# A change to a kernel

A Trainium2 kernel in raw Bass. Each change is traced through the code before it is run; then its result is given, and at the end why.

## The inputs

From the reference program:

~~~python
D_MODEL = 1024
BATCH = 1
SEQ = 256
DEPTH = 2
ROPE_THETA = 10000.0
MLA_HEADS = 8
MLA_NOPE_DIM = 64
MLA_ROPE_DIM = 32
MLA_V_DIM = 64
MLA_Q_RANK = 768
MLA_KV_RANK = 256
Q_BLOCK = 128
NSA_HEADS = 8
NSA_GROUPS = 2
NSA_HEADS_PER_GROUP = NSA_HEADS // NSA_GROUPS
NSA_HEAD_DIM = 64
CMP_BLOCK = 32
CMP_STRIDE = 16
CMP_HIDDEN = 2 * NSA_HEAD_DIM
SEL_BLOCK = 64
SEL_TOPN = 16
WINDOW = 512
NSA_Q_CHUNK = 64
FORCE_SCORE = 1e9
PEER_HEADS = 8
PEER_KEY_DIM = 128
PEER_N_KEYS = 128
PEER_N_EXPERTS = PEER_N_KEYS * PEER_N_KEYS
PEER_TOPK = 16
PEER_TOKEN_CHUNK = 128
DEEPNORM_ALPHA = (2 * DEPTH) ** 0.25
DEEPNORM_BETA = (8 * DEPTH) ** -0.25
LN_EPS = 1e-5
RMS_EPS = 1e-6
NEG_BIG = -1e30
MLA_MIX = MLA_HEADS * MLA_V_DIM
NSA_MIX = NSA_HEADS * NSA_HEAD_DIM
IN_WIDTHS = (MLA_Q_RANK, MLA_KV_RANK, MLA_ROPE_DIM, NSA_MIX,
             6 * NSA_GROUPS * NSA_HEAD_DIM, 3 * NSA_HEADS, 2 * D_MODEL)
IN_WIDTH = sum(IN_WIDTHS)
kernel_name = "hybrid_mla_nsa_peer_deepnorm"
~~~

The reference program's inputs, by name, type and shape:

~~~text
x: float32 [1, 256, 1024]
positions: int32 [1, 256]
ln_in_g: float32 [1024]
ln_in_b: float32 [1024]
w_in: float32 [2, 1024, 4408]
mla_q_norm: float32 [2, 768]
mla_w_uq: float32 [2, 768, 768]
mla_kv_norm: float32 [2, 256]
mla_w_ukv: float32 [2, 256, 1024]
nsa_cmp_k_pe: float32 [2, 32, 64]
nsa_cmp_k_w1: float32 [2, 2048, 128]
nsa_cmp_k_w2: float32 [2, 128, 64]
nsa_cmp_v_pe: float32 [2, 32, 64]
nsa_cmp_v_w1: float32 [2, 2048, 128]
nsa_cmp_v_w2: float32 [2, 128, 64]
w_branch_mla: float32 [2, 512, 1024]
w_branch_nsa: float32 [2, 512, 1024]
w_out: float32 [2, 1024, 1024]
ln1_g: float32 [2, 1024]
ln1_b: float32 [2, 1024]
peer_w_query: float32 [2, 1024, 1024]
peer_sub_keys: float32 [2, 8, 2, 128, 64]
peer_u: float32 [2, 16384, 1024]
peer_v: float32 [2, 16384, 1024]
ln2_g: float32 [2, 1024]
ln2_b: float32 [2, 1024]
~~~

## The kernel

This version passes the check below. Parts that the changes do not touch are left out, as marked.

~~~python
from contextlib import ExitStack
import numpy as np
import concourse.bass as bass
from concourse import mybir
F32 = mybir.dt.float32
F32R = mybir.dt.float32r
I32 = mybir.dt.int32
U32 = mybir.dt.uint32
BF16 = mybir.dt.bfloat16
ALU = mybir.AluOpType
ACT = mybir.ActivationFunctionType
AX = mybir.AxisListType
P = 128
SEQ, D, DEPTH = 256, 1024, 2
TT = SEQ // P
DK = D // P
HEADS = 8
NOPE, ROPE, VDIM = 64, 32, 64
# ... lines 19 to 24 left out
NKEYS, TOPK = 128, 16
# ... lines 26 to 44 left out
SLOTS = 4
# ... lines 46 to 53 left out
T_BR = T_MG + N_MG - 2
# ... lines 55 to 57 left out
FRONT = T_PQ + N_PQ
T_U = FRONT
T_V = T_U + NKEYS
# ... lines 61 to 64 left out
A_LAT, A_RMS, A_B, A_HID, A_KCVC, A_CS, A_ATT, A_BR, A_PQ, A_SCR, A_U, A_G = (
# ... lines 66 to 68 left out
O_USE = [A_ATT + ATT_ORDER.index(f"O{k}") for k in range(8)]
BR_USE = [A_ATT + ATT_ORDER.index("M0")] + [A_BR + c for c in range(N_BR - 1)]
MG_USE = [10, 11, 14, 15, 16, 18, 22, 23] + [A_ATT + ATT_ORDER.index(f"F{k}") for k in range(8)]
NACC = 222
R_RMS, R_HID, R_KCVC, R_CS, R_O, R_SCR, R_G = 0, 2, 4, 5, 7, 15, 23
# ... lines 74 to 79 stand in the diff
JB, TB = 4, 4
X_XT, X_CD, X_NQ, X_KT, X_Q, X_K, X_HT, X_PC, X_AT, X_XT2, X_PK = 0, 4, 6, 8, 10, 14, 18, 20, 24, 42, 44
NTR = 46
W_A, W_UQ, W_UKV, W_OUT, W_V = range(5)
NWIDE = 5
R_LAT, R_LN1, R_LN2 = TT, TT + 1, 2 * TT + 1
OPEN = 1
# ... lines 87 to 99 left out
def score_bank(acc, tr, wide, c, p):
    if c % 2 == 0:
        return wide[:, c // 2, 512 * p:512 * p + 512]
# ... lines 103 to 108 left out
    pass
FIRST = First(0)
def width_of(n):
# ... lines 112 to 117 stand in the diff
        self.apart = apart
    def link(self, ins):
        ins.then_inc(self.sem, 1)
# ... lines 121 to 133 left out
def build(nc, t, out):
    with ExitStack() as ctx:
        def sem(name):
            return ctx.enter_context(nc.semaphore(name))
        base = 16512
        def at(name, shape, dt, offset):
            return nc.alloc_sbuf_tensor_at(name, shape, dt, offset=base + offset)
        K = 1024
        big = at("big", [P, NKEYS // JB, SEQ // TB, JB, TB], F32, 0)
# ... lines 143 to 168 left out
        nqT = at("nqT", [P, HEADS // 2, SEQ], F32, 68 * K)
        nkT = at("nkT", [P, 4, SEQ], F32, 76 * K)
        cmpT = at("cmpT", [P, 4, SEQ], F32, 80 * K)
        blk = at("blk", [P, 2, 16, GROUPS * NCMP], F32, 84 * K)
        w1 = at("w1", [P, 2, 16, P], F32, 112 * K)
        gates = at("gates", [P, 16, SEQ], F32, 88 * K)
        sq = at("sq", [P, 8, SEQ], F32, 104 * K)
        nk_tok = at("nk_tok", [P, TT, 4, 2, HD], F32, 44 * K)
        sc = at("sc", [P, 2, 4, SEQ], F32, 104 * K)
        pT = at("pT", [P, 2, 2, 512], F32, 112 * K)
        hid_n = at("hid_n", [P, 2, P], F32, 104 * K)
        pcT = at("pcT", [16, HEADS, SEQ], F32, 120 * K)
# ... lines 181 to 188 stand in the diff
        w_lo = at("w_lo", [P, SLOTS, SEQ], F32R, o + 20 * K)
        raw = at("raw", [P, SLOTS, 1024], F32, o + 24 * K)
        lo = at("lo", [P, SLOTS, 1024], F32R, o + 24 * K)
        hi = at("hi", [P, SLOTS, 1024], F32R, o + 40 * K)
# ... lines 193 to 269 left out
        acc = ctx.enter_context(nc.psum_tensor("acc", [P, 2, 512], F32))
        tr = ctx.enter_context(nc.psum_tensor("tr", [P, 2, 512], F32))
        wide = ctx.enter_context(nc.psum_tensor("wide", [P, TT, 1024], F32))
# ... lines 273 to 276 left out
        slot_free = [sem(f"slot_free{s}") for s in range(SLOTS)]
        acc_ready = sem("acc_ready")
        acc_read = [sem("acc_read0"), sem("acc_read1")]
# ... lines 280 to 293 left out
        scores_copied = sem("scores_copied")
# ... lines 295 to 323 left out
        quarter_read = sem("quarter_read")
# ... lines 325 to 336 left out
        dve_step = sem("dve_step")
        route_step = sem("route_step")
        ln_step = sem("ln_step")
# ... lines 340 to 345 stand in the diff
        table_added = sem("table_added")
        gates_loaded = [sem(f"gates_loaded{s}") for s in range(SLOTS)]
        own_gates_loaded = sem("own_gates_loaded")
# ... lines 349 to 352 left out
        def _(sp):
            for free in slot_free:
# ... lines 355 to 361 left out
            def load(l, src, first, turns, skip=0, gated=False):
                with sp.Fori(0, turns) as q:
                    for s in range(SLOTS):
                        turn = l * TURNS + (q + first // SLOTS)
                        sp.wait_ge(slot_free[s], OPEN + turn)
# ... lines 367 to 369 left out
            def load_tile(l, n, src):
                s = n % SLOTS
                sp.wait_ge(slot_free[s], OPEN + l * TURNS + n // SLOTS)
                sp.dma_start(raw[:, s], src).then_inc(loaded[s], 16)
            def load_part(l, n, width):
                s = n % SLOTS
                sp.wait_ge(slot_free[s], OPEN + l * TURNS + n // SLOTS)
                sp.dma_start(raw[:, s, :width], t["front"][l, n, :, :width]).then_inc(loaded[s], 16)
            def load_past_own(l, first):
                for n in range(first, first + SLOTS):
                    if n == first + SLOTS - 1:
                        sp.wait_ge(slot_free[SLOTS - 1], OPEN + l * TURNS + n // SLOTS)
                        sp.sem_inc(loaded[SLOTS - 1], 16)
                    load_tile(l, n, t["front"][l, n])
            for l in range(DEPTH):
# ... lines 385 to 399 left out
                for c in range(N_BR):
                    n = T_BR + c
                    sp.wait_ge(slot_free[n % SLOTS], OPEN + l * TURNS + n // SLOTS)
# ... lines 403 to 429 left out
        def _(pool):
# ... lines 431 to 456 left out
            for l in range(DEPTH):
                pool.wait_ge(slot_free[SLOTS - 1], OPEN + l * TURNS)
# ... lines 459 to 461 left out
                def load_w1(q):
                    c, part = divmod(q, 4)
                    pool.dma_start(w1[:, c, 4 * part:4 * part + 4], t["cmp_w1"][l, :, c, 4 * part:4 * part + 4]).then_inc(w1_loaded, 16)
                for q, n in enumerate((T_A + 4, T_A + 6)):
                    pool.wait_ge(slot_free[n % SLOTS], OPEN + l * TURNS + n // SLOTS + 1)
                    load_w1(q)
                for first, chunks in ((0, range(1, 6)), (6, range(7, 8))):
                    for c in chunks:
                        pool.wait_ge(sq_done, l * N_LAT + c + 1)
                        nc.gpsimd.tensor_tensor(sq[:, first], sq[:, first], sq[:, c], ALU.add).then_inc(sq_sum, 1)
# ... lines 472 to 476 left out
                for q, n in ((6, T_B), (7, T_B + 2)):
                    pool.wait_ge(slot_free[n % SLOTS], OPEN + l * TURNS + n // SLOTS + 1)
# ... lines 479 to 487 left out
                for u in range(TABLED):
                    pool.wait_ge(spots_ready, l * TABLED + u + 1)
                    for k in range(TOPK):
                        pool.indirect_dma_start(table[l], bass.IndirectOffsetOnAxis(spots[:, u, k:k + 1], 0),
                                                picks[:, 2, 0, u * TOPK + k:u * TOPK + k + 1], None,
                                                compute_op=ALU.add).then_inc(table_added, 16)
# ... lines 494 to 500 left out
                pool.wait_ge(quarter_read, l + 1)
                pool.sem_inc(apart, 1)
                differences(FIRST, 1)
                pool.wait_ge(slot_free[(T_V - 1) % SLOTS], OPEN + l * TURNS + (T_V - 1) // SLOTS + 1)
# ... lines 505 to 507 left out
                with pool.Fori(1, NG // HOTS) as i:
# ... lines 509 to 511 left out
                def times_gates(first, last):
                    with pool.Fori(first, last) as i:
                        for e in range(SLOTS):
                            c = e + AHEAD
                            s = c % SLOTS
                            pool.wait_ge(gates_loaded[s], (l * (NKEYS // SLOTS - (s == SLOTS - 1)) + (i + (c // SLOTS + 1))) * 16)
                            part = big[:, i + c // JB, :NG, c % JB]
                            nc.gpsimd.tensor_tensor(part, part, gt[:, s].rearrange("p (g t) -> p g t", t=TB),
# ... lines 520 to 525 stand in the diff
                    pool.wait_ge(w_lo_done, l * NWHOLE + 48 + 28 * r)
                    pool.dma_start(ln_par[:, r], t["ln"][l * 2 + 2, r].partition_broadcast(P)).then_inc(ln_loaded, 16)
                times_gates(19, NKEYS // SLOTS - 1)
                pool.wait_ge(own_gates_loaded, (l + 1) * 16)
                own_part = big[:, NKEYS // JB - 1, :NG, JB - 1]
                nc.gpsimd.tensor_tensor(own_part, own_part, own_gt[:].rearrange("p (g t) -> p g t", t=TB),
# ... lines 532 to 535 left out
        def _(act):
            def split_hi(l, q, s, width=1024):
                act.wait_ge(loaded[s], (l * TURNS + q + 1) * 16)
                nc.scalar.activation(hi[:, s, :width], raw[:, s, :width], ACT.Identity).then_inc(hi_done, 1)
            def split_own_hi(l, nth):
                act.wait_ge(own_loaded, (l * 2 + nth + 1) * 16)
                nc.scalar.activation(own_hi[:], own_raw[:], ACT.Identity).then_inc(hi_done, 1)
# ... lines 543 to 547 left out
            def tile_used(l, q, s):
                act.wait_ge(slot_free[s], OPEN + l * TURNS + q + 1)
            def tr_copy(l, i, dst, src):
                act.wait_ge(tr_ready, l * NTR + i + 1)
                nc.scalar.activation(dst, src, ACT.Identity).then_inc(tr_read[i % 2], 1)
# ... lines 553 to 556 left out
            nc.scalar.activation(ident_r[:], ident[:], ACT.Identity).then_inc(masks_ready, 1)
            nc.scalar.activation(causal_r[:], causal[:], ACT.Identity).then_inc(masks_ready, 1)
            for l in range(DEPTH):
                warm_up(ACT.Gelu, l * 2 + 1)
                def transposed_hi(first, tt, dst):
                    for cg in range(2):
# ... lines 563 to 568 left out
                        nc.scalar.activation(dst(2 * tt + cg), src.rearrange("p (c t) -> p c t", c=4),
                                             ACT.Identity).then_inc(tr_hi, 1)
# ... lines 571 to 585 left out
                for c in range(N_LAT):
                    tile_used(l, (T_LAT + c) // SLOTS, (T_LAT + c) % SLOTS)
                    nc.scalar.activation(sq[:, c], acc[:, c % 2, :SEQ], ACT.Square).then_inc(sq_done, 1)
# ... lines 589 to 593 left out
                def gate_copy(c, split=True):
                    n, use = MG_TILE[c], MG_USE[c]
                    tile_used(l, n // SLOTS, n % SLOTS)
                    nc.scalar.activation(gates[:, c], acc[:, use % 2, :SEQ], ACT.Identity).then_inc(acc_read[use % 2], 1)
# ... lines 598 to 613 left out
                def heads_copy(i, part, width, bank, scale=1.0):
                    act.wait_ge(tr_ready, l * NTR + i + 1)
                    nc.scalar.activation(part, tr[:width, bank].rearrange("p (h t) -> p h t", h=4), ACT.Identity,
                                         scale=scale).then_inc(tr_read[bank], 1)
# ... lines 618 to 627 left out
                nc.scalar.activation(hid_n[:nb, 0], acc[:nb, A_HID % 2, :P], ACT.Gelu).then_inc(acc_read[A_HID % 2], 1)
                act.wait_ge(acc_ready, l * NREADY + R_HID + 2)
                nc.scalar.activation(hid_n[:nb, 1], wide[:nb, 1, :P], ACT.Gelu).then_inc(hid_ready, 1)
# ... lines 631 to 643 left out
                def copy_o(oi):
                    act.wait_ge(acc_ready, l * NREADY + R_O + oi + 1)
                    tt, i = divmod(oi, 4)
                    bank = O_USE[oi] % 2
                    nc.scalar.activation(oT_hi[:, i // 2, 2 * (i % 2):2 * (i % 2) + 2, tt * P:(tt + 1) * P],
                                         acc[:, bank, :256].rearrange("p (c t) -> p c t", c=2), ACT.Identity).then_inc(o_hi, 1)
# ... lines 650 to 670 left out
                for u in range(NU + 1):
                    if u == NU - 1:
                        for c in (N_MG - 2, N_MG - 1):
                            act.wait_ge(acc_read[MG_USE[c] % 2], OPEN + l * (NACC // 2) + MG_USE[c] // 2 + 1)
# ... lines 675 to 692 left out
                for q in range(4):
                    tile_step(l, T_BR + 4 + q)
                    act.wait_ge(mix_sum, l * 4 + q + 1)
                    nc.scalar.activation(xT_hi[:, 2 * q:2 * q + 2], mix[:, q % 2, 0].rearrange("p (f t) -> p f t", f=2),
                                         ACT.Identity).then_inc(mix_hi, 1)
# ... lines 698 to 702 left out
                warm_up(ACT.Gelu, l * 2 + 2)
                with act.Fori(0, N_PQ // SLOTS) as i:
                    for e in range(SLOTS):
                        tile_used(l, (i + (T_PQ + e) // SLOTS), (T_PQ + e) % SLOTS)
                        nc.scalar.activation(pqT[:, i * SLOTS + e], acc[:, e % 2, :SEQ],
                                             ACT.Identity).then_inc(acc_read[e % 2], 1)
                        split_hi(l, (i + (T_PQ + e + AHEAD) // SLOTS), (T_PQ + e + AHEAD) % SLOTS)
                for nth, c in enumerate(SCORE_ORDER):
                    act.wait_ge(acc_ready, l * NREADY + R_SCR + 2 * nth + 1)
                    ins = nc.scalar.activation(scr[:, 4 * c:4 * c + 4, 0:P],
                                               score_bank(acc, tr, wide, c, 0).rearrange("p (u n) -> p u n", u=4), ACT.Identity)
                    if c == 1:
# ... lines 715 to 720 stand in the diff
                    nc.scalar.activation(big[:, i * 2 + e // JB, :, e % JB], acc[:, e % 2, :SEQ].rearrange("p (g t) -> p g t", t=TB),
                                         ACT.Gelu).then_inc(acc_read[e % 2], 1)
                def after_gelu(i, e):
                    n = T_U + e + AHEAD
                    split_hi(l, (i * 2 + n // SLOTS), n % SLOTS)
                def unit_gates_exp(u):
                    act.wait_ge(route_step, route_base(l, u + 1))
                    part = picks[:, 2, 0, u * TOPK:(u + 1) * TOPK]
                    nc.scalar.activation(part, part, ACT.Exp, accum_out=usum[:, u:u + 1]).then_inc(unit_exp, 1)
# ... lines 730 to 743 stand in the diff
                    nc.scalar.activation(rows_i(i, e), rows_i(i, e), ACT.Abs).then_inc(distance_done, 1)
                def one_hot(i, e):
                    act.wait_ge(distance_done, l * NG + (i * HOTS + (e + 1)))
                    nc.scalar.activation(rows_i(i, e), rows_i(i, e), ACT.Relu, bias=ones[:, 0:1],
                                         scale=-1.0).then_inc(hot_i_ready, 1)
                for e in range(8):
                    if e == 7:
# ... lines 751 to 757 stand in the diff
                    if e < 7:
                        after_gelu(NKEYS // 8 - 1, e)
                one_hot(FIRST, 1)
# ... lines 761 to 764 left out
                with act.Fori(1, NG // HOTS - 1) as i:
# ... lines 766 to 771 left out
                def split_w_half_hi(j, tt):
                    g = slice(tt * NG, (tt + 1) * NG)
                    nc.scalar.activation(w_hi[:, j, tt * P:(tt + 1) * P].rearrange("p (g t) -> p g t", t=TB), big[:, 0, g, j],
                                         ACT.Identity).then_inc(w_half_hi, 1)
# ... lines 776 to 784 left out
                def split_w_hi(i, c, s):
                    act.wait_ge(gates_applied, l * NKEYS + (i * SLOTS + (c + 1)))
                    nc.scalar.activation(w_hi[:, s].rearrange("p (g t) -> p g t", t=TB), big[:, i + c // JB, :, c % JB],
                                         ACT.Identity).then_inc(w_hi_done, 1)
                for b in range(2):
                    act.wait_ge(acc_read[b], OPEN + l * (NACC // 2) + NACC // 2)
# ... lines 791 to 805 left out
                nc.scalar.activation(own_w_hi[:].rearrange("p (g t) -> p g t", t=TB), big[:, NKEYS // JB - 1, :, JB - 1],
                                     ACT.Identity).then_inc(w_hi_done, 1)
        @block.vector
        def _(dve):
            def split_lo(l, q, s):
                dve.wait_ge(hi_done, l * NT + q * SLOTS + s + 1)
                nc.vector.tensor_tensor(lo[:, s], raw[:, s], hi[:, s].bitcast(F32), ALU.subtract).then_inc(lo_done, 1)
            def split_lo_of(l, n):
# ... lines 814 to 817 left out
                else:
                    w = slice(0, width_of(n))
                    nc.vector.tensor_tensor(lo[:, s, w], raw[:, s, w], hi[:, s, w].bitcast(F32), ALU.subtract).then_inc(lo_done, 1)
# ... lines 821 to 825 left out
            def tile_used(l, q, s):
                dve.wait_ge(slot_free[s], OPEN + l * TURNS + q + 1)
# ... lines 828 to 835 left out
            def transposed_lo(layer, nth, g):
# ... lines 837 to 840 left out
                part = (slice(None), slice(4 * cg, 4 * cg + 4), slice(tt * P, (tt + 1) * P))
                nc.vector.tensor_tensor(xT_lo[part], src.rearrange("p (c t) -> p c t", c=4), xT_hi[part].bitcast(F32),
                                        ALU.subtract).then_inc(tr_read[cg] if narrow else wide_x_read, 1)
            def normalise(tt, nth, loads, chain, meanwhile=None):
                nc.vector.tensor_scalar(var[:, tt:tt + 1], mv[:, tt, 1:2], LN_EPS, None, ALU.add).then_inc(var_ready, 1)
# ... lines 846 to 851 left out
                for c in range(2):
                    half = slice(512 * c, 512 * c + 512)
                    nc.vector.scalar_tensor_tensor(out=xs[:, tt, half], in0=xs[:, tt, half], scalar=rstd[:, tt:tt + 1],
                                                   in1=ln_par[:, 1, half], op0=ALU.mult, op1=ALU.add).then_inc(x_ready, 1)
# ... lines 856 to 870 left out
            nc.vector.tensor_scalar(ones_b[:], iota[:], 0.0, 1.0, ALU.mult, ALU.add).then_inc(whole_ready, 1)
            for l in range(DEPTH):
# ... lines 873 to 891 left out
                if l == 0:
# ... lines 893 to 907 left out
                    nc.vector.tensor_scalar(ang[:, 1], ang[:, 1], -1.0, float(np.pi / 2), ALU.mult, ALU.add).then_inc(angles_ready, 1)
# ... lines 909 to 932 left out
                def sin_products(tt):
# ... lines 934 to 939 left out
                    nc.vector.tensor_copy(v_win[:, tt], wide[:, tt, ROT * HD:]).then_inc(wide_read[tt], 1)
# ... lines 941 to 948 left out
                for c in range(N_LAT):
                    dve.wait_ge(lat_hi, l * N_LAT + c + 1)
                    nc.vector.scalar_tensor_tensor(out=cq_lo[:, c], in0=acc[:, c % 2, :SEQ], scalar=lat_g[:, c:c + 1],
                                                   in1=cq_hi[:, c].bitcast(F32), op0=ALU.mult,
                                                   op1=ALU.subtract).then_inc(acc_read[c % 2], 1)
# ... lines 954 to 965 left out
                nc.vector.tensor_scalar(var[:, 0:TT], acc[:, 0, 0:TT], 1.0 / Q_RANK, RMS_EPS, ALU.mult,
                                        ALU.add).then_inc(acc_read[0], 1)
                dve.wait_ge(acc_ready, l * NREADY + R_RMS + 2)
                st.link(nc.vector.tensor_scalar(var[:, TT:2 * TT], acc[:, 1, 0:TT], 1.0 / KV_RANK, RMS_EPS, ALU.mult, ALU.add))
                nc.vector.tensor_copy(gsum[:, 0:TT], acc[:, 1, 0:TT]).then_inc(acc_read[1], 1)
# ... lines 971 to 1001 left out
                for tt in range(TT):
                    dve.wait_ge(wide_read[tt], OPEN + l * NWIDE + W_UQ + 1)
                    part = q_tok[:, tt, :, NOPE:]
# ... lines 1005 to 1018 left out
                for tt in range(TT):
                    dve.wait_ge(acc_read[tt], OPEN + l * (NACC // 2) + (A_B + tt) // 2 + 1)
# ... lines 1021 to 1031 left out
                nc.vector.tensor_copy(vc[:NCMP], acc[:NCMP, b, 64:64 + GROUPS * HD].rearrange(
                    "p (g d) -> p g d", g=GROUPS)).then_inc(acc_read[b], 1)
# ... lines 1034 to 1036 left out
                for tt in range(TT):
                    for par in range(2):
# ... lines 1039 to 1041 left out
                        if tt == TT - 1:
                            ins.then_inc(acc_read[par], 1)
                for par in range(2):
                    dve.wait_ge(acc_read[par], OPEN + l * (NACC // 2) + A_CS // 2 + 1)
# ... lines 1046 to 1085 left out
                def output_lo(oi):
                    tt, i = divmod(oi, 4)
                    bank = O_USE[oi] % 2
                    dve.wait_ge(o_hi, l * 8 + oi + 1)
                    part = (slice(None), i // 2, slice(2 * (i % 2), 2 * (i % 2) + 2), slice(tt * P, (tt + 1) * P))
                    nc.vector.tensor_tensor(oT_lo[part], acc[:, bank, :256].rearrange("p (c t) -> p c t", c=2),
                                            oT_hi[part].bitcast(F32), ALU.subtract).then_inc(acc_read[bank], O_STEPS[oi])
                def branch_out(c, dst):
# ... lines 1094 to 1097 left out
                    nc.vector.tensor_tensor(dst.rearrange("p (f t) -> p f t", f=2), acc[:, b].rearrange("p (f t) -> p f t", f=2),
                                            gates[:, 8 * e + 2 * q:8 * e + 2 * q + 2], ALU.mult).then_inc(acc_read[b], 1)
# ... lines 1100 to 1118 left out
                def mixed_lo(q):
                    dve.wait_ge(mix_hi, l * 4 + q + 1)
                    nc.vector.tensor_tensor(xT_lo[:, 2 * q:2 * q + 2], mix[:, q % 2, 0].rearrange("p (f t) -> p f t", f=2),
                                            xT_hi[:, 2 * q:2 * q + 2].bitcast(F32), ALU.subtract).then_inc(mixed_ready, 1)
                for q in range(4):
# ... lines 1124 to 1126 left out
                    for use in (BR_USE[q], BR_USE[4 + q]):
                        dve.wait_ge(acc_read[use % 2], OPEN + l * (NACC // 2) + use // 2 + 1)
                    nc.vector.tensor_tensor(mix[:, q % 2, 0], y_mla[:, q], mix[:, q % 2, 1], ALU.add).then_inc(mix_sum, 1)
# ... lines 1130 to 1133 left out
                def add_and_norm(nth, last_tile, use, request, loads, meanwhile=None, summed=None):
                    for tt in range(TT):
# ... lines 1136 to 1139 left out
                        nc.vector.scalar_tensor_tensor(out=xs[:, tt], in0=xs[:, tt], scalar=ALPHA, in1=wide[:, tt],
                                                       op0=ALU.mult, op1=ALU.add).then_inc(wide_read[tt], 1)
# ... lines 1142 to 1156 left out
                for nth, c in enumerate(SCORE_ORDER):
# ... lines 1158 to 1160 left out
                    if c == 1:
                        ins.then_inc(acc_read[1], 2)
                    else:
                        ins.then_inc(scores_copied, 1)
                dve.wait_ge(scores_copied, l * 6 + 6)
                for b in range(2):
                    dve.wait_ge(acc_read[b], OPEN + l * (NACC // 2) + A_U // 2)
                dve.sem_inc(apart, 1)
                def route(i, turn, splits):
# ... lines 1170 to 1175 left out
                    stages = [
# ... lines 1177 to 1198 left out
                        [lambda: nc.vector.tensor_reduce(unit_places, r_eq[:], AX.X, ALU.add)],
                    ]
                    u = i - 1
                    if 0 <= u < TABLED:
                        tabled = picks[:, 2, 0, u * TOPK:(u + 1) * TOPK]
                        stages[9].append(lambda: nc.vector.reciprocal(usum[:, u:u + 1], usum[:, u:u + 1]))
                        stages[10] += [
                            lambda: nc.vector.tensor_scalar(tabled, tabled, usum[:, u:u + 1], None, ALU.mult),
                            lambda: nc.vector.scalar_tensor_tensor(
                                out=expert[:], in0=picks[:, 0, 0, u * TOPK:(u + 1) * TOPK], scalar=128.0,
                                in1=picks[:, 1, 0, u * TOPK:(u + 1) * TOPK], op0=ALU.mult, op1=ALU.add)]
                    split_after = [round((len(stages) - 1) * (e + 0.5) / len(splits)) for e in range(len(splits))]
                    for g, stage in enumerate(stages):
                        if g == 9 and 0 <= u < TABLED:
                            dve.wait_ge(unit_exp, l * TABLED + u + 1)
                        for ins in stage:
                            rt.mark(ins())
                        if g == 11 and 0 <= u < TABLED:
                            nc.vector.tensor_scalar(spots[:, u], expert[:], 128.0, token[:], ALU.mult, ALU.add).then_inc(spots_ready, 1)
                        for e in splits:
                            if split_after[e - splits[0]] == g:
# ... lines 1220 to 1229 stand in the diff
                route(NKEYS // 8 - 1, NKEYS // 8 - 2, range(4, 11))
                nc.vector.tensor_copy(gsum[:, 0:1], gsum[:, 0:1]).then_inc(best_ready, 1)
                nc.vector.tensor_copy(places_b[:], picks[:, 1, 1]).then_inc(whole_ready, 1)
                dve.wait_ge(gate_exp, l + 1)
                g = picks[:, 2, 1].rearrange("p (h k) -> p h k", k=TOPK)
                st.link(nc.vector.tensor_reduce(gsum[:, :HEADS], g, AX.X, ALU.add))
# ... lines 1236 to 1238 left out
                after_route(NKEYS // 8 - 1, 3)
                tr_copy(l, X_PK, picksT[:, 0], tr[:, X_PK % 2, :P])
                after_route(NKEYS // 8 - 1, 4)
                tr_copy(l, X_PK + 1, picksT[:, 1], tr[:, (X_PK + 1) % 2, :P])
                for e in range(5, 7):
                    after_route(NKEYS // 8 - 1, e)
# ... lines 1245 to 1247 left out
                def gated_rows(i, e):
                    dve.wait_ge(apart_j_ready, l * NG + (i * HOTS + (e + 1)))
                    nc.vector.scalar_tensor_tensor(
                        out=rows_j(i, e), in0=wide[:, e % HOTS // 2, 512 * (e % 2):512 * (e % 2) + 512].rearrange("p (t j) -> p t j", t=4),
                        scalar=0.0, in1=picksT[:, 1, bass.ds(i * (4 * HOTS) + 4 * e, 4)].unsqueeze(2).broadcast_to([P, 4, P]),
                        op0=ALU.is_equal, op1=ALU.mult).then_inc(hot_j_ready, 1)
                def times_gates(i, c, s):
                    dve.wait_ge(gates_loaded[s], (l * (NKEYS // SLOTS - (s == SLOTS - 1)) + (i + (c // SLOTS + 1))) * 16)
                    part = big[:, i + c // JB, :NG, c % JB]
                    nc.vector.tensor_tensor(part, part, gt[:, s].rearrange("p (g t) -> p g t", t=TB),
                                            ALU.mult).then_inc(gates_applied, 1)
                gated_rows(FIRST, 0)
                dve.wait_ge(quarter_read, l + 1)
                dve.sem_inc(apart, 1)
                gated_rows(FIRST, 1)
                tile_used(l, (T_V - 1) // SLOTS, (T_V - 1) % SLOTS)
                dve.sem_inc(apart, 1)
                def gate_gelu(i, e):
                    dve.wait_ge(acc_ready, l * NREADY + R_G + 1 + (i * HOTS + e))
                    part = big[:, :, bass.ds(i * HOTS + (NG + e), 1)].rearrange("p a g j t -> p (a g) j t")
                    nc.vector.tensor_tensor(part, acc[:, e % 2].rearrange("p (t a j) -> p a j t", t=TB, j=JB), part,
# ... lines 1269 to 1274 stand in the diff
                    gated_rows(FIRST, e + 2) if e < 2 else gated_rows(1, e - 2)
                    gate_gelu(0, e)
                with dve.Fori(1, NG // HOTS - 1) as i:
# ... lines 1278 to 1280 left out
                def split_w_half_lo(j, tt, nth):
                    g = slice(tt * NG, (tt + 1) * NG)
                    dve.wait_ge(w_half_hi, l * 4 + nth + 1)
                    part = w_hi[:, j, tt * P:(tt + 1) * P].bitcast(F32).rearrange("p (g t) -> p g t", t=TB)
                    nc.vector.tensor_tensor(w_lo[:, j, tt * P:(tt + 1) * P].rearrange("p (g t) -> p g t", t=TB), big[:, 0, g, j],
                                            part, ALU.subtract).then_inc(w_half_lo, 1)
# ... lines 1287 to 1293 left out
                def split_w_lo(i, c, s):
                    dve.wait_ge(w_hi_done, l * NWHOLE + (i * SLOTS + (c - 1)))
                    part = w_hi[:, s].bitcast(F32).rearrange("p (g t) -> p g t", t=TB)
                    nc.vector.tensor_tensor(w_lo[:, s].rearrange("p (g t) -> p g t", t=TB), big[:, i + c // JB, :, c % JB], part,
                                            ALU.subtract).then_inc(w_lo_done, 1)
                for b in range(2):
                    dve.wait_ge(acc_read[b], OPEN + l * (NACC // 2) + NACC // 2)
# ... lines 1301 to 1307 stand in the diff
                        n = T_V + e + AHEAD
                        split_lo(l, (i + n // SLOTS), n % SLOTS)
                        split_w_lo(i, e + AHEAD, n % SLOTS)
                for e in range(SLOTS):
# ... lines 1312 to 1317 left out
                nc.vector.tensor_tensor(own_w_lo[:].rearrange("p (g t) -> p g t", t=TB), big[:, NKEYS // JB - 1, :, JB - 1],
                                        own_w_hi[:].bitcast(F32).rearrange("p (g t) -> p g t", t=TB), ALU.subtract).then_inc(w_lo_done, 1)
# ... lines 1320 to 1324 left out
        def _(pe_):
            mm = nc.tensor.matmul
# ... lines 1327 to 1330 left out
            def tile_ready(l, q, s):
                pe_.wait_ge(lo_done, l * NT + q * SLOTS + s + 1)
            def acc_free(l, use):
                pe_.wait_ge(acc_read[use % 2], OPEN + l * (NACC // 2) + use // 2)
# ... lines 1335 to 1339 left out
            def columns_tile(s, xh, xl, bank, part=None):
                for k in range(DK):
                    c = slice(k * P, (k + 1) * P)
                    dst = acc[:, bank, :SEQ]
                    mm(dst, lo[:, s, c], xh[:, k], start=k == 0, stop=False)
                    mm(dst, hi[:, s, c], xl[:, k], start=False, stop=False)
# ... lines 1346 to 1351 stand in the diff
                for tt in tts:
                    tok = slice(tt * P, (tt + 1) * P)
                    for k, (a, w) in enumerate(((al, w_hi_part), (ah, w_lo_part), (ah, w_hi_part))):
                        for h, off in enumerate(offsets):
                            ins = mm(wide[:, tt, 512 * h:512 * h + width], a[:, tok], w[:, off:off + width],
                                     start=first and k == 0, stop=last and k == 2)
                if TT - 1 in tts:
                    ins.then_inc(slot_free[s], 1)
                elif last:
                    ins.then_inc(half_ready, 1)
            for free in (*acc_read, *tr_read, *wide_read):
# ... lines 1363 to 1365 left out
            def keep_clock(dst, n):
                for _ in range(n):
                    mm(dst, ident_r[:], causal_r[:].unsqueeze(1).broadcast_to([P, 4, P]), start=True, stop=True)
            keep_clock(acc[:, 1], 20)
            for l in range(DEPTH):
# ... lines 1371 to 1388 left out
                def first_tile(n, bank, first, nth):
# ... lines 1390 to 1400 left out
                    ins.then_inc(slot_free[s], 1)
# ... lines 1402 to 1441 left out
                for k in range(2):
                    tile_ready(l, 0, k)
                    product(k, 0, xT_hi, lo)
                    product(k, 1, xT_hi, lo).then_inc(slot_free[k], 1)
# ... lines 1446 to 1465 left out
                def latent_ready(c):
                    pe_.wait_ge(acc_read[c % 2], OPEN + l * (NACC // 2) + (A_LAT + c) // 2 + 1)
# ... lines 1468 to 1484 left out
                for q in range(N_B):
# ... lines 1486 to 1497 left out
                    ins.then_inc(slot_free[s], 1)
# ... lines 1499 to 1542 left out
                pe_.wait_ge(acc_read[A_HID % 2], OPEN + l * (NACC // 2) + A_HID // 2 + 1)
# ... lines 1544 to 1557 left out
                pe_.wait_ge(acc_read[b], OPEN + l * (NACC // 2) + A_KCVC // 2 + 1)
# ... lines 1559 to 1603 left out
                def outputs(u):
                    kind, hg, tt, oi, trs = unit(u)
                    bank = O_USE[oi] % 2
# ... lines 1607 to 1636 left out
                def branch_tile(c):
                    n, bank = T_BR + c, BR_USE[c] % 2
# ... lines 1639 to 1648 left out
                    ins.then_inc(slot_free[s], 1)
                def outputs_read(oi):
                    use = O_USE[oi]
                    pe_.wait_ge(acc_read[use % 2], OPEN + l * (NACC // 2) + use // 2 + 1)
# ... lines 1653 to 1698 left out
                def pq_tile(i, e):
                    s, q = (T_PQ + e) % SLOTS, (T_PQ + e) // SLOTS
                    pe_.wait_ge(acc_read[e % 2], OPEN + l * (NACC // 2) + (i * 2 + (A_PQ + e) // 2))
                    tile_ready(l, (i + q), s)
                    columns_tile(s, xT_hi, xT_lo, e % 2)
# ... lines 1704 to 1709 left out
                for c in SCORE_ORDER:
                    if c == 0:
                        for b in range(2):
                            pe_.wait_ge(acc_read[b], OPEN + l * (NACC // 2) + A_PQ // 2 + 2)
                    elif c == 1:
                        for b in range(2):
                            pe_.wait_ge(acc_read[b], OPEN + l * (NACC // 2) + A_SCR // 2)
                    for r in range(4):
                        for p in range(2):
                            rows = slice(p * HD, (p + 1) * HD)
                            tt, h = divmod(4 * c + r, HEADS)
                            ins = mm(score_bank(acc, tr, wide, c, p)[:, r * P:(r + 1) * P], pqT[rows, h, tt * P:(tt + 1) * P], keys[rows, h],
# ... lines 1722 to 1728 stand in the diff
                    columns_tile(s, xT_hi, xT_lo, e % 2, part)
                def apart_j(i, e, fresh):
                    dst = wide[:, e // 2, 512 * (e % 2):512 * (e % 2) + 512].rearrange("p (t j) -> p t j", t=4)
                    ins = mm(dst, places_b[:], next_b[:, bass.ds(i * (4 * HOTS) + 4 * e, 4)].unsqueeze(2).broadcast_to([P, 4, P]),
                             start=fresh, stop=not fresh, skip_group_check=True)
                    if fresh:
# ... lines 1735 to 1745 stand in the diff
                    if e == 5:
                        pe_.wait_ge(picks_ready, l + 1)
# ... lines 1748 to 1753 stand in the diff
                def gates_of(i, e):
                    pe_.wait_ge(acc_read[e % 2], OPEN + l * (NACC // 2) + (i * 2 + (A_G + e) // 2))
                    pe_.wait_ge(hot_i_ready, l * NG + (i * HOTS + (e + 1)))
                    pe_.wait_ge(hot_j_ready, l * NG + (i * HOTS + (e + 1)))
                    for r in range(4):
                        ins = mm(acc[:, e % 2, r * P:(r + 1) * P], rows_i(i, e)[:, r], rows_j(i, e)[:, r], start=True, stop=True)
# ... lines 1760 to 1766 left out
                with pe_.Fori(1, NG // HOTS - 1) as i:
# ... lines 1768 to 1770 left out
                def v_tile(i, e, first, last, tts=range(TT)):
                    s, q = (T_V + e) % SLOTS, (T_V + e) // SLOTS
                    pe_.wait_ge(w_lo_done, l * NWHOLE + (i * SLOTS + (e - 1)))
                    tile_ready(l, (i + q), s)
# ... lines 1775 to 1801 left out
def lay_out(a):
    L = DEPTH
    w_in = a["w_in"]
    def columns(w, first, width=P):
        part = w[:, first:first + width]
# ... lines 1807 to 1861 left out
~~~

## The check

Each version is built for the chip and then run in the instruction-level simulator with its race detector on. The run must end, and the outputs must be finite and agree with the reference within bounds. A version can fail by a data race, a semaphore race, a deadlock, NaN or inf, wrong values, a read of memory that it has not written, or a refusal by the build. The simulator fills memory that was never written with NaN and refuses most reads of bytes that still belong to an earlier tile.

## Change 1, to the kernel above

~~~diff
--- before.py
+++ after.py
@@ -74,6 +74,7 @@
 NG = P // 4
 NREADY = R_G + NG
 TABLED = HEADS
+SUMMED = NKEYS - 2
 BLANKS = 8
 NTABLE = TABLED * TOPK * 16
 HOTS = 4
@@ -112,6 +113,8 @@
     if T_UQ <= n < T_UQ + N_UQ:
         return HEADS * QKD
     return 2 * WB if T_B <= n < T_B + N_B else 1024
+def u_bank(acc, wide, e):
+    return acc[:, e % 2] if e % 4 < 2 else wide[:, 0, 512 * (e % 2):512 * (e % 2) + 512]
 class Steps:
     def __init__(self, eng, sem, base, per_pass, apart=None):
         self.eng, self.sem, self.base, self.per_pass, self.n = eng, sem, base, per_pass, 0
@@ -181,8 +184,8 @@
         scr = at("scr", [P, 16, 2 * NKEYS], F32, 112 * K)
         o = 128 * K
         xs = at("xs", [P, TT, D], F32, o)
-        xT_hi = at("xT_hi", [P, DK, SEQ], F32R, o + 8 * K)
-        xT_lo = at("xT_lo", [P, DK, SEQ], F32R, o + 16 * K)
+        xT = at("xT", [P, 2, DK, SEQ], F32R, o + 8 * K)
+        xT_hi, xT_lo = xT[:, 0], xT[:, 1]
         hot_i = at("hot_i", [P, HOTS, 4, P], F32, o + 8 * K)
         hot_j = at("hot_j", [P, HOTS, 4, P], F32, o + 16 * K)
         w_hi = at("w_hi", [P, SLOTS, SEQ], F32R, o + 16 * K)
@@ -340,6 +343,8 @@
         pool_step = sem("pool_step")
         warm_step = sem("warm_step")
         stored = sem("stored")
+        low_copied = sem("low_copied")
+        gelu_done = sem("gelu_done")
         table_blank = sem("table_blank")
         unit_exp = sem("unit_exp")
         spots_ready = sem("spots_ready")
@@ -520,6 +525,7 @@
                                                     ALU.mult).then_inc(gates_applied, 1)
                 for b in range(2):
                     pool.wait_ge(acc_read[b], OPEN + l * (NACC // 2) + A_G // 2)
+                pool.wait_ge(gelu_done, (l + 1) * SUMMED)
                 pool.wait_ge(gates_applied, l * NKEYS + AHEAD)
                 for r in range(2):
                     times_gates((0, 12)[r], (12, 19)[r])
@@ -715,6 +721,16 @@
                         ins.then_inc(acc_read[0], 2)
                     else:
                         ins.then_inc(scores_copied, 1)
+                def copy_low(i, e):
+                    n = T_U + e
+                    tile_used(l, (i * 2 + n // SLOTS), n % SLOTS)
+                    nc.scalar.activation(big[:, i * 2 + e // JB, :, e % JB],
+                                         u_bank(acc, wide, e)[:, SEQ:].rearrange("p (g t) -> p g t", t=TB),
+                                         ACT.Identity).then_inc(low_copied, 1)
+                def gelu_sum(i, e):
+                    act.wait_ge(acc_read[e % 2], OPEN + l * (NACC // 2) + (i * 4 + ((A_U + e) // 2 + 1)))
+                    part = big[:, i * 2 + e // JB, :, e % JB]
+                    nc.scalar.activation(part, part, ACT.Gelu).then_inc(gelu_done, 1)
                 def gelu_tile(i, e):
                     n = T_U + e
                     tile_used(l, (i * 2 + n // SLOTS), n % SLOTS)
@@ -730,14 +746,17 @@
                 after_gelu(0, 0)
                 for i in range(TABLED):
                     for e in range(8):
-                        gelu_tile(i, e)
                         if i + e > 0:
+                            copy_low(i, e - 1)
+                            if i + e > 1:
+                                gelu_sum(i, e - 2)
                             after_gelu(i, e)
                         if e == 6:
                             unit_gates_exp(i)
-                with act.Fori(TABLED, NKEYS // 8 - 1) as i:
+                for i in range(TABLED, NKEYS // 8 - 1):
                     for e in range(8):
-                        gelu_tile(i, e)
+                        copy_low(i, e - 1)
+                        gelu_sum(i, e - 2)
                         after_gelu(i, e)
                 def distances(i, e):
                     act.wait_ge(differences_ready, l * NG + (i * HOTS + (e + 1)))
@@ -751,7 +770,13 @@
                         distances(FIRST, 0)
                         one_hot(FIRST, 0)
                         distances(FIRST, 1)
-                    gelu_tile(NKEYS // 8 - 1, e)
+                    if e < 7:
+                        copy_low(NKEYS // 8 - 1, e - 1)
+                        gelu_sum(NKEYS // 8 - 1, e - 2)
+                    if e == 6:
+                        gelu_sum(NKEYS // 8 - 1, e - 1)
+                    if e >= 6:
+                        gelu_tile(NKEYS // 8 - 1, e)
                     if e == 3:
                         act.wait_ge(best_ready, l + 1)
                         nc.scalar.activation(picks[:, 2, 1], picks[:, 2, 1], ACT.Exp).then_inc(gate_exp, 1)
@@ -1220,10 +1245,17 @@
                                 after_route(turn, e)
                         rt.settle()
                     rt.end()
-                def after_route(i, e):
+                def u_sum(i, e):
+                    dve.wait_ge(low_copied, l * SUMMED + (i * 8 + (e + 1)))
+                    part = big[:, i * 2 + e // JB, :, e % JB]
+                    nc.vector.tensor_tensor(part, u_bank(acc, wide, e)[:, :SEQ].rearrange("p (g t) -> p g t", t=TB), part,
+                                            ALU.add).then_inc(acc_read[e % 2], 1)
+                def after_route(i, e, summed=True):
+                    if summed:
+                        u_sum(i, e - 1)
                     n = T_U + e + AHEAD
                     split_lo(l, (i * 2 + n // SLOTS), n % SLOTS)
-                after_route(0, 0)
+                after_route(0, 0, False)
                 route(0, 0, (1, 2, 3))
                 for i in range(NKEYS // 8 - 2):
                     route(i + 1, i, range(4, 12))
@@ -1269,6 +1301,7 @@
                                             ALU.mult).then_inc(acc_read[e % 2], 1)
                 for b in range(2):
                     dve.wait_ge(acc_read[b], OPEN + l * (NACC // 2) + A_G // 2)
+                dve.wait_ge(gelu_done, (l + 1) * SUMMED)
                 for c in range(2):
                     times_gates(0, c, c)
                 for e in range(HOTS):
@@ -1301,7 +1334,7 @@
                 for j in range(2):
                     split_w_half_lo(j, 1, 2 + j)
                 times_gates(0, 2, 2)
-                after_route(NKEYS // 8 - 1, 7)
+                after_route(NKEYS // 8 - 1, 7, False)
                 split_w_lo(0, 2, 2)
                 with dve.Fori(0, NKEYS // SLOTS - 2) as i:
                     for e in range(SLOTS):
@@ -1346,6 +1379,15 @@
                     ins = mm(dst, hi[:, s, c], xh[:, k], start=False, stop=k == DK - 1)
                     if part is not None and k == 3:
                         ins.then_inc(part, 1)
+                ins.then_inc(slot_free[s], 1)
+            def summed_tile(s, bank, part=None):
+                for k in range(DK):
+                    c = slice(k * P, (k + 1) * P)
+                    if k < DK - 1:
+                        mm(bank, hi[:, s, c], xT[:, :, k], start=k == 0, stop=False)
+                    ins = mm(bank[:, :SEQ], lo[:, s, c], xT_hi[:, k], start=False, stop=False)
+                    if k == DK - 1:
+                        ins = mm(bank, hi[:, s, c], xT[:, :, k], start=False, stop=True)
                 ins.then_inc(slot_free[s], 1)
             def rows_tile(s, ah, al, first, last, width, offsets, tts=range(TT), hi_lo=None):
                 w_hi_part, w_lo_part = hi_lo if hi_lo is not None else (hi[:, s], lo[:, s])
@@ -1722,7 +1764,12 @@
                                      start=True, stop=True)
                             if r == 3:
                                 ins.then_inc(acc_ready, 1)
-                def u_tile(i, e, part=None):
+                def u_tile(i, e, uses_between):
+                    s, q = (T_U + e) % SLOTS, (T_U + e) // SLOTS
+                    pe_.wait_ge(acc_read[e % 2], OPEN + l * (NACC // 2) + (i * 4 + ((A_U + e) // 2 - uses_between)))
+                    tile_ready(l, (i * 2 + q), s)
+                    summed_tile(s, u_bank(acc, wide, e))
+                def whole_tile(i, e, part=None):
                     s, q = (T_U + e) % SLOTS, (T_U + e) // SLOTS
                     pe_.wait_ge(acc_read[e % 2], OPEN + l * (NACC // 2) + (i * 4 + (A_U + e) // 2))
                     tile_ready(l, (i * 2 + q), s)
@@ -1735,11 +1782,18 @@
                         ins = mm(dst, ones_b[0:1], minus_iota[0:1].unsqueeze(1).broadcast_to([1, 4, P]),
                                  start=False, stop=True, skip_group_check=True)
                     ins.then_inc(apart_j_ready, 1)
-                with pe_.Fori(0, NKEYS // 8 - 1) as i:
+                for e in range(8):
+                    if e == 2:
+                        pe_.wait_ge(scores_copied, l * 6 + 6)
+                    u_tile(0, e, 0 if e < 2 else 1)
+                with pe_.Fori(1, NKEYS // 8 - 1) as i:
                     for e in range(8):
-                        u_tile(i, e)
+                        u_tile(i, e, 1)
                 for e in range(8):
-                    u_tile(NKEYS // 8 - 1, e, quarter_read if e == 7 else None)
+                    if e < 6:
+                        u_tile(NKEYS // 8 - 1, e, 1)
+                    else:
+                        whole_tile(NKEYS // 8 - 1, e, quarter_read if e == 7 else None)
                     if e == 4:
                         pe_.wait_ge(best_ready, l + 1)
                         transpose_heads(X_PK, [picks[:, 0, 1]], P)
@@ -1748,6 +1802,8 @@
                         transpose_heads(X_PK + 1, [picks[:, 2, 1]], P)
                     if e == 6:
                         pe_.wait_ge(whole_ready, 4 + l + 1)
+                        for b in range(2):
+                            pe_.wait_ge(acc_read[b], OPEN + l * (NACC // 2) + (A_U + NKEYS - 4) // 2)
                         wide_free(l, W_V)
                         for q in range(HOTS):
                             apart_j(0, q, True)
~~~

### Trace

1. The hunks in order.
 - `SUMMED = 126`.
 - `u_bank` maps tile e to `acc[:, e%2]` when `e%4 < 2`, else to `wide[:, 0]`, half `e%2`.
 - One `xT` [P,2,8,256] replaces two tensors.
 - New semaphores `low_copied` and `gelu_done`; Pool waits on `gelu_done`.
 - ACT gains `copy_low` and `gelu_sum`, and its `Fori` is unrolled. The tail of turn 15 changes.
 - DVE gains `u_sum` inside `after_route`, plus a `gelu_done` wait.
 - PE gains `summed_tile` and a new `u_tile`. The old one becomes `whole_tile`, used for tiles 126 and 127. A `scores_copied` wait precedes tile 2, and an `acc_read` wait precedes `apart_j`.

2. Layout of `xT`. Each half is 8*256*4 = 8 KiB, so hi sits at o+8K and lo at o+16K, the old addresses. `xT[:, :, k]` is [P,2,256] with a step of 2048 elements, all inside one partition's row. The moving count is 512, one bank. A 2-D destination against a 3-D moving operand already appears in `keep_clock` with `[P,4,P]`. Both operands are F32R.

3. Arithmetic of `summed_tile`. At k=0 the 512-wide product has `start=True`, so columns 0..255 get hi·hi and 256..511 get hi·lo. `lo` against `xT_hi[:, k]` then accumulates on `bank[:, :SEQ]`, whose bits are set. The Trainium skill's PSUM page says a first matmul clears the bits of the whole bank and later ones add where a bit is set. At k=7 the narrow product goes first and the 512-wide one closes the group. Low half plus high half is the same three-product sum as `columns_tile`. `slot_free` hangs on the last matmul.

4. Is `wide[:, 0]` free at tile 2? Scores c=0 use `wide[:, 0]`, c=2 `wide[:, 1]`, and c=1 uses acc, since only that c increments `acc_read`. The other three c, copied by two engines, give `scores_copied` 6, and PE waits `l * 6 + 6` before e=2. Tiles 0 and 1 wait `acc_read` at OPEN+base+A_U//2, the score reads of acc.

5. Reuse of four banks with two semaphores. Let m = (A_U+n)//2. Tile n shares a bank with n-4, and n-2 shares its semaphore. The wait is m-1 uses, which includes n-4. Trips: n=4 waits A_U//2+1, met by the sum of tile 0. n=8 (i=1, e=0) waits A_U//2+4-1 = 3 sums, tiles 0, 2, 4; tile 4 is the `acc[:,0]` owner. n=125 likewise needs 121. Each increment comes from one DVE queue in order, so no other increment meets the value.

6. Negative e. `copy_low(i, -1)`: -1//4 = -1 and -1%4 = 3, giving block 2i-1, column 3, tile 8i-1; `u_bank(-1)` is wide half 1, the same as e=7. `gelu_sum(i, -2)`: block 2i-1, column 2, semaphore 0. `u_sum(i, 10)` from splits up to 11: block 2i+2, column 2, `u_bank` 10%4=2, count 8i+11. All name the tile meant.

7. Counts. ACT copies tiles 0..6 in turn 0, each further turn starts from the previous turn's tile 7, and turn 15 ends at (15,5): 126. `gelu_sum` reaches (15,4) at e=6 and then (15,5): 126. DVE: `route(0,0,(1,2,3))` sums 0..2, turns 0..13 run e=4..11 (sums to tile 114), `range(4,11)` sums up to (15,1), then `after_route` 3, 4, 5, 6 sum (15,2)..(15,5): 126. `after_route(…, 7, False)` adds none. With two `gelu_tile`, `acc_read` still takes 128 U increments.

8. Ordering of one tile. ACT `tile_used` gives PE done; `low_copied` gives DVE; `acc_read` at m+1 gives ACT's Gelu. Banks: ACT reads bank n while DVE reads bank n-1, different banks. DVE reads bank n only after ACT has finished it. PE refills after DVE. `u_sum` has one PSUM and one SBUF input, fp32, legal for VectorE.

9. Could the slower ACT overwrite `hi` early? Step e splits tile e+3 into the slot of tile e-1, and `copy_low(e-1)` has just waited for tile e-1. `lo` follows `hi_done`. The order of splits is unchanged.

10. Deadlock, steady state. ACT step e: copy e-1, gelu e-2 (needs sum e-2, DVE step e-1), hi e+3. DVE step e: sum e-1 (needs ACT's copy), lo e+3. PE tile e+3 needs lo and sum e-1. Every dependency points to an earlier or the same step, so there is no cycle.

11. Deadlock through `unit_exp`. DVE waits it at stage 9 of `route(i+1, i, …)`. ACT produces it at (i,6), after `gelu_sum(i,4)`, which needs `after_route(i,5)`. Some stages are left out, but `g == 11` exists, so len ≥ 12. With 12 stages the second split falls at round(11*1.5/8) = 2; even at 20 stages it is round(3.6) = 4, below 9.

12. Deadlock in the tail. `gate_exp` needs ACT (15,3): copy (15,2), gelu (15,1). Tile (15,2) needs sum (14,6), and sum (15,1) is already in the last route. `tr_copy` X_PK needs PE tile (15,4), hence sum (15,0). The next needs tile (15,5), hence sum (15,1). DVE then sums (15,5) before `split_lo`, which waits for ACT's split after `gelu_sum(15,5)` and `gelu_tile(15,6)`. `whole_tile(15,6)` needs sum (15,4), from `after_route(15,5)`. It closes.

13. `apart_j` into wide. The wait is (A_U+124)//2, so 62 uses of each parity are read, through tiles 122 and 123, the last wide tiles. Tiles 124 and 125 are in acc, and 126 and 127 wait for all earlier uses.

14. `scr` shares blocks 28..31 of `big`. `copy_low` waits for the same PE tile as the old `gelu_tile`, so its writes come no earlier. The DVE sum and the later Gelu follow that write.

15. Readers of `big`. Pool and DVE both wait `(l + 1) * SUMMED` before `times_gates`, and `gate_gelu` comes after DVE's wait. Tiles 126 and 127 are covered by `acc_read` at A_G//2. The `acc_read` increments of ACT at 126 and 127 follow PE waits on all DVE sums, so the change of incrementer is ordered.

16. `rows_i`, `rows_j` and the `differences` lines are left out. `quarter_read` still comes from `columns_tile` of tile 127, as before, so the reuse of `xT` keeps its guard.

17. Weighing. No fault found. The riskiest new access is PE writing `wide[:, 0]` with the relaxed `acc_read` count; `(A_U + e) // 2 - uses_between`, the `scores_copied` wait and the wait before `apart_j` close it. Residual risk lies in left-out uses of `xT_hi` as a view and in the group check on the narrow matmuls. The forecast is a pass.

Verdict before the run: it passes the check (chance of passing: 84 in 100).

### Result

The version deadlocked.

~~~text
DeadlockException: Deadlock detected!
simulate(): machine quiescent with 7 timeline(s) still parked — deadlock:
  Core 0: ACT waits for PL, PL waits for PE, PE waits for ACT.
  The program has branches, so an instruction said to be still to come may never run.
  Core 0: ACT is stuck at I-3596 (Activation, kernel.py:763): differences_ready (Sem166) is 6 and must be >= 7. PL I-1470 (TensorTensor, kernel.py:503) adds 1 on each pass of its loop, and PL is stuck in that loop at I-15737; 11 more instructions would add to it.
  Core 0: PL is stuck at I-15737 (FusedRegOps, just before kernel.py:503): acc_ready (Sem111) is 25 and must be >= 26. PE I-12286 (Matmult, kernel.py:1815) would add 1, but comes 4 instructions after I-12282, where PE is stuck; 44 more instructions would add to it.
  Core 0: PE is stuck at I-12282 (EventSemaphore, just before kernel.py:1815): acc_read0 (Sem112) is 96 and must be >= 97. ACT I-3818 (Activation, kernel.py:603) would add 1, but comes 104 instructions after I-3596, where ACT is stuck; 101 more instructions would add to it.
  Core 0: DVE is stuck at I-7151 (EventSemaphore, just before kernel.py:1289): gelu_done (Sem181) is 125 and must be >= 126. ACT I-4174 (Activation, kernel.py:733) would add 1, but comes 301 instructions after I-3596, where ACT is stuck; 124 more instructions would add to it.
  Core 0: SP is stuck at I-15684 (FusedRegOps, just before kernel.py:372): slot_free0 (Sem107) is 50 and must be >= 51. PE I-12429 (Matmult, kernel.py:1398) would add 1, but comes 91 instructions after I-12282, where PE is stuck; 30 more instructions would add t
~~~

## Trying a fix

DVE is stuck with `gelu_done` at 125 where 126 is needed, which is `(l + 1) * SUMMED` in layer 0. The rest is a ring behind it: PE lacks `acc_read0` 97, Pool lacks `acc_ready` 26, ACT lacks `differences_ready` 7; SP's line is cut. DVE's `gate_gelu` comes after its wait, so `acc_read0` does not advance. The missing Gelu is tile 6. The added guard `if i + e > 1:` is meant to skip tiles -2 and -1, at turn 0, steps 0 and 1. It is also false at i = 1, e = 0, where `gelu_sum(1, -2)` names tile 6. Step 7 of the trace missed this. The repair must supply that call; lowering `SUMMED` would leave tile 6 without its Gelu. The outer `i + e > 0` excludes only (0, 0), correctly.

~~~diff
--- before.py
+++ after.py
@@ -749,5 +749,5 @@
                         if i + e > 0:
                             copy_low(i, e - 1)
-                            if i + e > 1:
+                            if i > 0 or e > 1:
                                 gelu_sum(i, e - 2)
                             after_gelu(i, e)
~~~

Turn 0 gives Gelus 0 to 5, turn 1 starts with tile 6, and the total is 126. The new call waits for the sum of tile 6, which DVE makes in `after_route(0, 7)` after the copy at ACT's step (0, 7); no cycle arises. Uncounted increments follow counted ones on one queue. The remaining risk is a race or wrong value in the gate phase or layer 1, which the stop hid; a pass is likely. Chance of passing: 88 in 100.

The patched version passed the check.

The run confirms that tile 6's Gelu was the one missing: both layers now end with outputs within bounds. It was not run on a chip. The patch cures the fault, adds no wait but the one inside the restored call and gives up nothing of the change; no other printed guard has the slip. The "ring" in the cause leads through DVE: PE lacks an `acc_read0` increment from DVE's `gate_gelu`.

## Why change 1 failed

The deciding rule comes from the code: a wait for `(l + 1) * SUMMED` passes only if that many increments can be issued without anything that needs the wait to pass first. Layer 0 issues 125. By the message the next one stands on ACT behind a wait that cannot pass while DVE is stuck, so no order of events makes up for the missing call. Before the change `gelu_tile(i, e)` ran for every tile without a guard, and its `acc_read` increment was what later readers waited for. A chip would hang too: the Trainium skill's page on debugging hangs lists unsatisfiable semaphore waits as a cause.

The trace in hindsight. Step 7 went wrong. It says that `gelu_sum` "reaches (15,4) at e=6 and then (15,5): 126". Only the last index was traced, and every earlier tile was assumed present. The guard was not evaluated at the first step of turn 1, although it is printed. There `copy_low(1, -1)` passes its own guard (1 > 0) while `gelu_sum(1, -2)` fails (1 > 1 is false). Listing turn 0 as tiles 0..5 and turn 1 as starting at 7 shows the gap.

Step 6 checked what index -2 names, not whether the call is made. Step 10 speaks of the steady state, where "gelu e-2" is present, and so did not test the guard. Step 15 let the waits on `(l + 1) * SUMMED` order the readers without a true count of increments, and step 17's "No fault found" rests on these. The counts for copies, DVE sums and `acc_read` in steps 5, 7 and 13 stand, and the patched version passed with them unchanged.

To carry over. When a software pipeline is unrolled over turn and offset with prologue guards, evaluate each guard at the first offsets of turn 1 as well as turn 0. Count the emitted increments tile by tile against the constant that the final wait demands.
